# A change to a kernel

A Trainium2 kernel in raw Bass. Each change is traced through the code before it is run; then its result is given, and at the end why.

## The inputs

From the reference program:

~~~python
D_MODEL = 1024
BATCH = 1
SEQ = 512
DEPTH = 1
HEAD_DIM = 64
RWKV_HEADS = 8
RWKV_DIM = RWKV_HEADS * HEAD_DIM
LORA_W = 64
LORA_A = 64
LORA_G = 128
RWKV_COLS = 3 * RWKV_DIM + LORA_W + LORA_A + LORA_G
ATTN_PATTERNS = ((128, 1), (512, 4), (2048, 16))
ATTN_HEADS_PER_GROUP = 4
ATTN_HEADS = ATTN_HEADS_PER_GROUP * len(ATTN_PATTERNS)
ATTN_DIM = ATTN_HEADS * HEAD_DIM
ATTN_COLS = 3 * ATTN_DIM
ATTN_OUT_DIM = ATTN_HEADS_PER_GROUP * HEAD_DIM
ROT_DIM = HEAD_DIM // 4
ROPE_THETA = 500000.0
N_BRANCH = 2
IN_COLS = RWKV_COLS + ATTN_COLS + N_BRANCH * D_MODEL
MOE_GROUPS = 4
EXPERTS_PER_GROUP = 8
N_EXPERTS = MOE_GROUPS * EXPERTS_PER_GROUP
TOP_K_INNER = 2
D_EXPERT = D_MODEL // 2
MOE_BLOCK = 128
NORM_EPS = 1e-6
GN_EPS = 64e-5
DEPTH_2 = 2
CHUNK = 64
N_HEADS_A = 8
N_IDX_HEADS = 8
D_IDX = 64
TOPK_MAX = 256
Q_BLOCK = 128
N_HEADS_B = 8
N_PAST_CHUNKS = 8
BAND = (N_PAST_CHUNKS + 1) * CHUNK
REL_LO = -(CHUNK - 1)
REL_HI = 256
N_REL = REL_HI - REL_LO + 1
EPS = 1e-6
def setup_inputs(seed=0):
    out = dict(first_inputs(seed))
    for name, value in second_inputs(seed + 1).items():
        if name != "x":
            out[name + "_2"] = value
    return out
def setup_inputs(seed=0):
    import zlib
    import numpy as np
    out = dict(_drawn_inputs(seed))
    spreads = {}
    factors = {'gn_w': 2.832,
     'q_norm_g': 8.0,
     'k_norm_g': 8.0,
     'b_merge': 4.344,
     'b_router_group': 4.395,
     'b_router_expert': 3.527,
     'g_mix_2': 8.0,
     'b_in_2': 7.071,
     'qn_a_2': 8.0,
     'kn_a_2': 8.0,
     'qn_b_2': 8.0,
     'kn_b_2': 8.0,
     'rel_bias_2': 8.0,
     'g_ffn_2': 6.74}
    for name, (base, spread) in spreads.items():
        noise = np.random.default_rng([zlib.crc32(name.encode()), seed]).standard_normal(out[name].shape)
        drawn = base * np.exp(spread * noise) if base else spread * noise
        out[name] = jnp.asarray(drawn.astype(out[name].dtype))
    for name, factor in factors.items():
        out[name] = (out[name] * factor).astype(out[name].dtype)
    return out
~~~

## The kernel

This version passes the check below. Parts that the changes do not touch are left out, as marked.

~~~python
from contextlib import ExitStack
import numpy as np
import concourse.bass as bass
from concourse import mybir
F32 = mybir.dt.float32
I32 = mybir.dt.int32
ALU = mybir.AluOpType
ACT = mybir.ActivationFunctionType
AX = mybir.AxisListType.X
NEG = -1e30
SENT = -3e38
EPS = 1e-6
COLS = {}
# ... lines 14 to 18 left out
    COLS[_name] = (_n, _w)
    _n += _w
NCOLS = _n
CONS = {}
# ... lines 23 to 29 stand in the diff
def constants():
    c = np.zeros((128, NCONS), np.float32)
    def put(name, v):
        o, w = CONS[name]
        c[:, o:o + w] = v
# ... lines 35 to 50 left out
    put("OL", (r > t) & ~same)
    put("reset", (np.arange(512)[None, :] % 64 != 0) * 1.0)
# ... lines 53 to 58 stand in the diff
    toe = np.stack([np.where(x, 0.0, NEG) for x in m], 1).astype(np.float32).reshape(128, 3 * 896)
    return c, toe
# ... lines 61 to 65 left out
        self.sem, self.q, self.seen = sem, [], {}
# ... lines 67 to 74 left out
def wait(eng, deps):
    for sem, v in flat(deps):
        if eng.seen.get(id(sem), 0) < v:
            eng.seen[id(sem)] = v
            eng.q.append(lambda e, s=sem, v=v: e.wait_ge(s.h, v) and None)
def op(eng, fn, *deps):
    wait(eng, deps)
    eng.sem.v += 1
    eng.q.append(lambda e: fn(e).then_inc(eng.sem.h, 1))
    return (eng.sem, eng.sem.v)
def program(nc, T, out, dbg=None):
# ... lines 86 to 90 left out
    PE, V, A, G, SP = (Engine(newsem()) for _ in range(5))
    TOP = 52000
    arena = ctx.enter_context(nc.sbuf_tensor("arena", [128, TOP], F32))
    psum = ctx.enter_context(nc.psum_tensor("psum", [128, 8, 512], F32))
    pos = [0]
    def al(*shape):
        n = int(np.prod(shape))
        a = arena[:, pos[0]:pos[0] + n]
        pos[0] += n
        assert pos[0] <= TOP, pos[0]
        if len(shape) == 2:
            a = a.rearrange("p (a b) -> p a b", a=shape[0])
        if len(shape) == 3:
            a = a.rearrange("p (a b c) -> p a b c", a=shape[0], b=shape[1])
        return a
    def v(fn, *deps):
        return op(V, fn, (V.sem, V.sem.v), *deps)
    def s(fn, *deps):
        return op(A, fn, (A.sem, A.sem.v), *deps)
    def mm(items, *deps):
        def fn(e):
            for o, l, r, a, b in items:
                i = e.matmul(o, l, r, start=a, stop=b)
            return i
        return op(PE, fn, *deps)
    def tp(items, *deps):
        def fn(e):
            for o, i_ in items:
                i = e.transpose(o, i_, ident)
            return i
        return op(PE, fn, *deps)
    def dma(eng, sem, o, i, *deps):
        wait(eng, deps)
        sem.v += 16
        eng.q.append(lambda e: e.dma_start(o, i).then_inc(sem.h, 16))
        return (sem, sem.v)
    def barrier():
        pts = [(x.sem, x.sem.v) for x in (PE, V, A, G)]
        for x in (PE, V, A, G):
            wait(x, pts)
    free = [None] * 8
    turn = [0]
    held = set()
    def bank():
        while turn[0] % 8 in held:
            turn[0] += 1
        i = turn[0] % 8
        turn[0] += 1
        return i, psum[:, i, :], free[i]
    NW = 3
    ring = al(NW, 4096)
# ... lines 142 to 149 stand in the diff
        return i, view, t
    cpool = [newsem(16) for _ in range(12)]
    cturn = [0]
    def small(o, i, *deps):
        dma(G, cpool[cturn[0]], o, i, *deps)
    def load_done():
        c = cpool[cturn[0]]
        cturn[0] = (cturn[0] + 1) % len(cpool)
        n = cpool[cturn[0]]
        wait(G, [(n, n.v)])
        return (c, c.v)
    def small1(o, i, *deps):
        small(o, i, *deps)
        return load_done()
    def tt(o, a, b, f, *deps):
        return v(lambda e: e.tensor_tensor(o, a, b, f), *deps)
    def ts(o, a, s1, s2, f1, f2=None, *deps):
        if f2 is None:
            return v(lambda e: e.tensor_scalar(o, a, s1, s2, f1), *deps)
        return v(lambda e: e.tensor_scalar(o, a, s1, s2, f1, f2), *deps)
    def stt(o, a, sc, b, f1, f2, *deps):
        return v(lambda e: e.scalar_tensor_tensor(out=o, in0=a, scalar=sc, in1=b, op0=f1, op1=f2), *deps)
    def act(o, a, f, *deps, **kw):
        return s(lambda e: e.activation(o, a, f, **kw), *deps)
    def red(o, a, f, *deps):
        return v(lambda e: e.tensor_reduce(o, a, AX, f), *deps)
    def cp(o, a, *deps):
        return v(lambda e: e.tensor_copy(o, a), *deps)
    def acp(o, a, *deps):
        return s(lambda e: e.activation(o, a, ACT.Copy), *deps)
    M, AD, SU, MX = ALU.mult, ALU.add, ALU.subtract, ALU.max
    con = al(NCONS)
    colb = al(NCOLS)
    X = al(4, 1024)
    hT = al(8, 512)
# ... lines 185 to 187 left out
    C0 = load_done()
    def K(name, lo=0, hi=None):
        o, w = CONS[name]
        return con[:, o + lo:o + (w if hi is None else hi)]
# ... lines 192 to 197 stand in the diff
    def bci(a, w):
        return a.unsqueeze(2).to_broadcast([a.shape[0], a.shape[1], w])
    def rsqrt(o, a, scale, eps, *deps):
        ts(o, a, scale, eps, M, AD, *deps)
        act(o, o, ACT.Sqrt, (V.sem, V.sem.v))
        return v(lambda e: e.reciprocal(o, o), (A.sem, A.sem.v))
    def norm_T(scale, shift, *deps):
# ... lines 205 to 213 left out
        for k in range(8):
            i, b, f = bank()
            p = tp([(b[:, t * 128:(t + 1) * 128], xn[:, t, k * 128:(k + 1) * 128]) for t in range(4)], q, f, C0)
            if shift is None:
                free[i] = ts(hT[:, k, :], b, scale(k), None, M, None, p)
            else:
                free[i] = ts(hT[:, k, :], b, scale(k), shift(k), M, AD, p)
        pos[0] = m
        return (V.sem, V.sem.v)
    def gemm_T(src, w, evac, *deps):
        nk = src.shape[0] // 128
        sl, W, t = wload(src, nk, w)
        for cb in range(w // 128):
            i, b, f = bank()
            p = mm([(b, W[:, k, cb * 128:(cb + 1) * 128], hT[:, k, :], k == 0, k == nk - 1) for k in range(nk)],
                   t, f, *deps)
            free[i] = evac(cb, b, p)
        wfree[sl] = (PE.sem, PE.sem.v)
    def gemm_N(XT, src, w, evac, *deps):
        nk = src.shape[0] // 128
        sl, W, t = wload(src, nk, w)
        for tb in range(4):
            i, b, f = bank()
            p = mm([(b[:, 0:w], XT[:, k, tb * 128:(tb + 1) * 128], W[:, k, :], k == 0, k == nk - 1)
                    for k in range(nk)], t, f, *deps)
            free[i] = evac(tb, b[:, 0:w], p)
        wfree[sl] = (PE.sem, PE.sem.v)
    flip = [0]
    def evac_copy(o, b, p):
        flip[0] ^= 1
        return acp(o, b, p) if flip[0] else cp(o, b, p)
    def allpts():
        return [(V.sem, V.sem.v), (A.sem, A.sem.v)]
    def rope_tables(posi):
        cs = al(4, 8)
        sn = al(4, 8)
# ... lines 250 to 273 left out
        pos[0] = m
# ... lines 275 to 287 left out
        pos[0] = m
# ... lines 289 to 301 left out
        pos[0] = m
    def transpose_heads(Z, n, OT, *deps):
        for j in range(n):
# ... lines 305 to 358 stand in the diff
        if name in D:
            small(D[name] if dst is None else dst(D[name]), ap, (PE.sem, PE.sem.v), allpts())
            done = load_done()
# ... lines 362 to 368 stand in the diff
    m_raw = pos[0]
    U = al(14, 514)
    om = al(14)
    v(lambda e: e.memset(U, 0.0))
    zero = (V.sem, V.sem.v)
    c0 = 0
# ... lines 375 to 382 left out
    for j in range(14):
        ts(US[:, j, :], U[:, j, 1:513], om[:, j:j + 1], None, M, None, (A.sem, A.sem.v))
        stt(US[:, j, :], U[:, j, 0:512], mup[:, j:j + 1], US[:, j, :], M, AD)
        stt(US[:, j, :], U[:, j, 2:514], mun[:, j:j + 1], US[:, j, :], M, AD)
    barrier()
    pos[0] = m_raw
    lora = al(2, 512)
# ... lines 390 to 392 left out
    omka = al(4)
# ... lines 394 to 401 left out
    LD = load_done()
    act(US[0:64, 12, :], US[0:64, 12, :], ACT.Tanh)
    act(US[:, 13, :], US[:, 13, :], ACT.Sigmoid)
    xready = (A.sem, A.sem.v)
    ka = colb[:, COLS["ka"][0]:COLS["ka"][0] + 4]
    ts(omka, ka, -1.0, 1.0, M, AD)
    ist = K("ist")
    hp = [slice(0, 64), slice(64, 128)]
    def c3(a):
        return a.rearrange("p (c t) -> p c t", t=64)
    def each(o, l, r, *deps):
        items = []
        for c in range(8):
            cc = slice(c * 64, c * 64 + 64)
            for h in hp:
# ... lines 417 to 422 stand in the diff
        kk = al(512)
        t1 = al(512)
        t2 = al(512)
        kds = al(512)
        Vn = al(512)
# ... lines 428 to 431 left out
        q = act(t2, b, ACT.Sqrt, p, (V.sem, V.sem.v))
        free[i] = q
        ts(t2, t2, 1e-12, None, MX, None, q)
        v(lambda e: e.reciprocal(t2, t2))
# ... lines 436 to 526 stand in the diff
        i, b, f = bank()
        p = mm([(b[hp[h], c:c + 1], t1[hp[h], c * 64:c * 64 + 64], col("rk", pr)[hp[h], :], True, True)
                for c in range(8) for h in range(2)], q, f)
        free[i] = cp(bon, b[:, 0:8], p)
        yb = []
        for d in range(2):
            i, b, f = bank()
            held.add(i)
            yb.append((i, b))
            wait(PE, [f])
# ... lines 537 to 544 stand in the diff
                Sc, Sn = st[d][:, step % 2, :], st[d][:, (step + 1) % 2, :]
# ... lines 546 to 553 stand in the diff
                    q = cp(SA[d], U1[:, cc], (PE.sem, PE.sem.v))
                items = []
# ... lines 556 to 561 left out
                if step < 7:
                    i, b, f = bank()
# ... lines 564 to 576 stand in the diff
            free[yb[d][0]] = q
            held.discard(yb[d][0])
# ... lines 579 to 595 left out
        free[i] = q = tt(Y, Y, b, M, p)
        i, b, f = bank()
# ... lines 598 to 609 stand in the diff
    Z = al(4, 1536)
    gq = al(64)
    gk = al(64)
    small(gq, T["q_norm_g"].to_broadcast([128, 64]))
    small(gk, T["k_norm_g"].to_broadcast([128, 64]))
    cs, sn = rope_tables(T["pos1"])
    for n in range(5):
        w = 512 if n < 4 else 256
        def ev(tb, b, p, n=n, w=w):
            if n < 3:
                return evac_copy(Z[:, tb, n * 512:n * 512 + w], b, p)
# ... lines 621 to 633 stand in the diff
    jobs = []
    for hh in range(4):
        for tb in range(4):
            pieces = []
            qs = None
            for g in range(3):
                hd = g * 4 + hh
                hs = hp[hd % 2]
                lo, hi = (max(tb - 1, 0), min(tb + 2, 4)) if g == 0 else (0, 4)
# ... lines 643 to 703 stand in the diff
    def merge(XTa, wa, ga, ba, XTb, wb, gb, bb, wo, post):
        m = pos[0]
# ... lines 706 to 708 left out
        for half in range(4):
# ... lines 710 to 712 left out
            for cb in range(2):
                d = half * 2 + cb
                cs_ = slice(cb * 128, cb * 128 + 128)
                for n in range(2):
                    i, b, f = bank()
                    p = mm([(b, Wg[n][:, k, cs_], hT[:, k, :], k == 0, k == 7) for k in range(8)], tg, f)
                    q = act(g[:, n, :], b, ACT.Sigmoid, p, (V.sem, V.sem.v), bias=(ba, bb)[n](d))
# ... lines 720 to 728 left out
            wfree[slg] = wfree[slw] = (PE.sem, PE.sem.v)
        q = (V.sem, V.sem.v)
        for n in range(2):
            gemm_N(mT, wo[:, n * 512:(n + 1) * 512], 512, lambda tb, b, p, n=n: post(tb, n, b, p), q)
# ... lines 733 to 739 stand in the diff
            view = ring[:, i, at:at + nk * w].rearrange("p (k n) -> p k n", k=nk)
            t = dma(SP, wsem[i], view, src.rearrange("(k p) n -> p k n", p=128), wfree[i])
            views.append(view)
            at += nk * w
# ... lines 744 to 750 stand in the diff
    pos[0] = persistent
# ... lines 752 to 763 left out
    free[i] = tt(lg, b[:, 0:144].rearrange("p (a b) -> p a b", a=4), bc(br, 4), AD, p)
# ... lines 765 to 780 left out
    fm = al(4)
# ... lines 782 to 790 left out
    e1 = al(4, 32)
# ... lines 792 to 819 left out
    pos[0] = m_moe
# ... lines 821 to 837 left out
    for e_ in range(32):
# ... lines 839 to 842 left out
        wfree[sg] = wfree[su] = (PE.sem, PE.sem.v)
        q = (V.sem, V.sem.v)
        sd, Wd, td = wload(T["w_down"][0, e_], 4, 1024)
        for tb in range(4):
            for n in range(2):
# ... lines 848 to 850 left out
                xs = X[:, tb, n * 512:(n + 1) * 512]
                free[i] = stt(xs, b, gate[:, tb, e_:e_ + 1], xs, M, AD, p)
        ard[u] = p
        wfree[sd] = p
# ... lines 855 to 885 stand in the diff
            for hb in range(2):
                i, b, f = bank()
                for j in range(4):
                    q = ts(dg, ident, mod[:, at + hb * 4 + j:at + hb * 4 + j + 1], None, M, None,
# ... lines 890 to 1025 stand in the diff
                q = tt(gx, b, gt[:, n_, n * 512:(n + 1) * 512], M, p)
                xs = X[:, tb, n * 512:(n + 1) * 512]
# ... lines 1028 to 1032 left out
        hq = norm_T(lambda k: scf[:, k:k + 1], lambda k: mod[:, 24 + k:25 + k], allpts())
# ... lines 1034 to 1036 left out
        for n in range(6):
# ... lines 1038 to 1040 left out
            if n == 0:
                wait(PE, [hq])
            ffn_up(aT2, n * 4, Wg, Wu, w // 128, gs, tg, tu, None)
            wfree[sg] = wfree[su] = (PE.sem, PE.sem.v)
# ... lines 1045 to 1079 left out
    for L in range(2):
# ... lines 1081 to 1099 left out
    T = {k: nc.dram_tensor(f"in_{k}", x.shape, mybir.dt.from_np(x.dtype), kind="ExternalInput").ap()
         for k, x in arrays.items()}
# ... lines 1102 to 1107 left out
~~~

## The check

Each version is built for the chip and then run in the instruction-level simulator with its race detector on. The run must end, and the outputs must be finite and agree with the reference within bounds. A version can fail by a data race, a semaphore race, a deadlock, NaN or inf, wrong values, a read of memory that it has not written, or a refusal by the build. The simulator fills memory that was never written with NaN and refuses most reads of bytes that still belong to an earlier tile. The race detector takes semaphore waits and drains, with what follows from them, as order. Queue order serves between TensorE's matmuls and transposes, except in the row-tile case below; on another engine it does not order a compute instruction's write after an earlier compute instruction's read, whatever the distance. It also counts as data races, when nothing orders them, two engines on one PSUM bank and 32-partition quadrant, reads included; two matmuls from different row tiles of one tiling mode into one bank and quadrant; and two Pool instructions in which different Q7 cores both read or both write the same 16 partitions, the cores being counted from each operand's start partition. A wait on an engine's compute instruction covers its earlier compute instructions. Most reads of SBUF or PSUM bytes last written under another tensor's name are refused, padding included.

## Change 1, to the kernel above

~~~diff
--- before.py
+++ after.py
@@ -23,7 +23,7 @@
 _n = 0
 for _name, _w in [("ident", 128), ("ones", 128), ("blk", 128), ("ist", 64), ("US", 64), ("LS", 64), ("UI", 64),
                   ("LI", 64), ("DU", 64), ("DL", 64), ("OU", 64), ("OL", 64), ("reset", 512), ("invf", 8),
-                  ("chunk", 128)]:
+                  ("chunk", 128), ("before", 128), ("tok", 4)]:
     CONS[_name] = (_n, _w)
     _n += _w
 NCONS = _n
@@ -53,6 +53,8 @@
     half = np.arange(8, dtype=np.float32)
     put("invf", (np.float32(500000.0) ** (-(half * np.float32(2.0 / 16)))).astype(np.float32)[None, :])
     put("chunk", np.where((p < 64) & (q >= 64), NEG, 0.0))
+    put("before", p < q)
+    put("tok", p + 128 * np.arange(4)[None, :])
     rel = p - (np.arange(896)[None, :] - 384)
     a = np.abs(rel)
     m = [(a <= 64), (a <= 256) & (a % 4 == 0), (a <= 1024) & (a % 16 == 0)]
@@ -142,8 +144,9 @@
     wsem = [newsem(16) for _ in range(NW)]
     wfree = [None] * NW
     wturn = [0]
+    nring = [NW]
     def wload(src, nk, w):
-        i = wturn[0] % NW
+        i = wturn[0] % nring[0]
         wturn[0] += 1
         view = ring[:, i, 0:nk * w].rearrange("p (k n) -> p k n", k=nk)
         t = dma(SP, wsem[i], view, src.rearrange("(k p) n -> p k n", p=128), wfree[i])
@@ -192,6 +195,9 @@
     def col(name, i):
         return colb[:, COLS[name][0] + i:COLS[name][0] + i + 1]
     ident = K("ident")
+    cact = al(8)
+    mods = al(96)
+    arow = al(512)
     persistent = pos[0]
     def bc(a, n):
         return a.unsqueeze(1).to_broadcast([a.shape[0], n, a.shape[1]])
@@ -305,54 +311,71 @@
             i, b, f = bank()
             p = tp([(b[:, t * 128:(t + 1) * 128], Z[:, t, j * 128:(j + 1) * 128]) for t in range(4)], f, C0, *deps)
             free[i] = evac_copy(OT[:, j, :], b, p)
+    def transpose_pad(Z, n, OT, *deps):
+        z = op(G, lambda e: e.memset(OT, 0.0), *deps)
+        for j in range(n):
+            i, b, f = bank()
+            p = tp([(b[:, t * 128:(t + 1) * 128], Z[:, t, j * 128:(j + 1) * 128]) for t in range(4)], f, C0, *deps)
+            q1 = acp(OT[0:64, 2 * j, :], b[0:64, :], p, z)
+            q2 = cp(OT[64:128, 2 * j + 1, :], b[64:128, :], p, z)
+            free[i] = [q1, q2]
+        return [q1, q2]
     def attention(jobs, wmax, *deps):
         m = pos[0]
-        NB = 2
-        S = al(NB, wmax)
-        PT = al(NB, wmax)
-        nm = al(NB, 1)
-        l = al(NB, 1)
-        st = [dict() for _ in jobs]
-        sfree = [None] * NB
-        pfree = [None] * NB
+        NS, NP = 3, 2
+        S = al(NS, wmax)
+        PT = al(NP, wmax)
+        nm = al(NS, 1)
+        l = al(NS, 1)
+        n_ = len(jobs)
+        e_done = [None] * n_
+        wid = [0] * n_
+        ptd = [None] * n_
+        read = [None] * NS
+        pv = [None] * NP
         def scores(n):
-            qT, pieces, o = jobs[n]
-            u = n % NB
+            pieces, o, half = jobs[n]
+            u = n % NS
             at = 0
-            for kT, fill, vs in pieces:
-                w = kT.shape[-1]
+            for qt, kt, fill, vs in pieces:
+                w = kt.shape[-1]
                 i, b, f = bank()
-                p = mm([(b[:, 0:w], qT, kT, True, True)], f, *deps)
-                free[i] = fill(S[:, u, at:at + w], b[:, 0:w], [p, sfree[u]])
+                p = mm([(b[:, 0:w], qt, kt, True, True)], f, *deps)
+                free[i] = fill(S[:, u, at:at + w], b[:, 0:w], [p, read[u]])
                 at += w
-            st[n]["w"] = at
+            wid[n] = at
             q = v(lambda e: e.tensor_reduce(nm[:, u, :], S[:, u, 0:at], AX, MX, negate=True))
-            st[n]["e"] = act(S[:, u, 0:at], S[:, u, 0:at], ACT.Exp, q, bias=nm[:, u, :], accum_out=l[:, u, :])
-        def rest(n):
-            qT, pieces, o = jobs[n]
-            u = n % NB
-            w = st[n]["w"]
-            vs = [x for _, _, c in pieces for x in c]
-            q = None
+            e_done[n] = act(S[:, u, 0:at], S[:, u, 0:at], ACT.Exp, q, bias=nm[:, u, :], accum_out=l[:, u, :])
+        def turn_(n):
+            u, up = n % NS, n % NP
+            w = wid[n]
+            v(lambda e: e.reciprocal(l[:, u, :], l[:, u, :]), e_done[n])
+            q = ts(S[:, u, 0:w], S[:, u, 0:w], l[:, u, :], None, M)
+            ptd[n] = []
             for at in range(0, w, 512):
                 e_ = min(at + 512, w)
                 i, b, f = bank()
-                p = tp([(b[:, x - at:x - at + 128], S[:, u, x:x + 128]) for x in range(at, e_, 128)], f, st[n]["e"])
-                free[i] = q = evac_copy(PT[:, u, at:e_], b[:, 0:e_ - at], [p, pfree[u]])
-            sfree[u] = p
+                p = tp([(b[:, x - at:x - at + 128], S[:, u, x:x + 128]) for x in range(at, e_, 128)], f, q)
+                free[i] = acp(PT[:, up, at:e_], b[:, 0:e_ - at], p, pv[up])
+                ptd[n].append(free[i])
+            read[u] = p
+        def out_(n):
+            pieces, o, half = jobs[n]
+            up = n % NP
+            vs = [x for pc in pieces for x in pc[3]]
+            nv = len(vs)
             i, b, f = bank()
-            nv = len(vs)
-            p = mm([(b[:, 0:64], PT[:, u, j * 128:(j + 1) * 128], vs[j], j == 0, j == nv - 1) for j in range(nv)],
-                   f, allpts())
-            pfree[u] = p
-            v(lambda e: e.reciprocal(l[:, u, :], l[:, u, :]))
-            free[i] = ts(o, b[:, 0:64], l[:, u, :], None, M, None, p)
-            sfree[u] = [sfree[u], free[i]]
-        for n in range(len(jobs) + 1):
-            if n < len(jobs):
+            p = mm([(b[half, 0:128], vs[j], PT[:, up, j * 128:(j + 1) * 128], j == 0, j == nv - 1)
+                    for j in range(nv)], f, ptd[n])
+            pv[up] = p
+            free[i] = evac_copy(o, b[half, 0:128], p)
+        for n in range(n_ + 2):
+            if n < n_:
                 scores(n)
-            if n:
-                rest(n - 1)
+            if 0 <= n - 1 < n_:
+                turn_(n - 1)
+            if n >= 2:
+                out_(n - 2)
         pos[0] = m
     D = dbg or {}
     def tap(name, ap, dst):
@@ -362,7 +385,39 @@
             for x in (PE, V, A, G):
                 wait(x, [done])
     h1 = norm_T(lambda k: col("norm1", k), None, C0)
+    cc_ = colb[:, COLS["c"][0]:COLS["c"][0] + 8]
+    q = act(cact, cc_, ACT.Sigmoid, C0)
+    cready = tt(cact, cact, cc_, M, q)
     w_in = T["w_in"][0]
+    def modulation():
+        i_m, bm, fm = bank()
+        held.add(i_m)
+        rfree = None
+        for L in range(2):
+            for n in range(12):
+                sl, W, t = wload(T["w_ada_2"][L][:, n * 512:(n + 1) * 512], 8, 512)
+                i, b, f = bank()
+                held.add(i)
+                for k in range(8):
+                    p = mm([(b[0:1, :], cact[:, k:k + 1], W[:, k, :], k == 0, k == 7)], t, f, cready)
+                    if k < 7:
+                        yield
+                wfree[sl] = p
+                held.discard(i)
+                free[i] = q = act(arow[0:1, :], b[0:1, :], ACT.Copy, p, rfree)
+                yield
+                c = L * 48 + n * 4
+                rfree = mm([(bm[:, c + j:c + j + 1], arow[0:1, j * 128:(j + 1) * 128], K("ones")[0:1, 0:1], True, True)
+                            for j in range(4)], q, fm)
+                yield
+        free[i_m] = cp(mods, bm[:, 0:96], rfree)
+        held.discard(i_m)
+        yield
+    filler = [None]
+    def work(n=1):
+        for _ in range(n):
+            if filler[0] is not None and next(filler[0], "end") == "end":
+                filler[0] = None
     yT = al(4, 512)
     m_rwkv = pos[0]
     US = al(14, 512)
@@ -417,6 +472,93 @@
                 rr = r[h, cc] if r.shape[1] == 512 else r[h, :]
                 items.append((o[h, cc], l[h, cc], rr, True, True))
         return mm(items, *deps)
+    nring[0] = 2
+    filler[0] = modulation()
+    xflat = X.rearrange("p a b -> p (a b)")
+    spare = [xflat[:, n * 512:(n + 1) * 512] for n in range(8)]
+    spare += [ring[:, 2, n * 512:(n + 1) * 512] for n in range(4)]
+    def prepare(pr, d, kk, t1, Vn, kds, vn_done, out):
+        rT, kT = US[:, pr, :], US[:, 4 + pr, :]
+        R, W1T, U1, MrbT, MrkT, Bn, Kn, e1 = out
+        if d == 0:
+            lw, cum, a, e3, Aa, Bb, Kt, An, MakT, Dm, Dt, Lt = (al(512) for _ in range(12))
+        else:
+            lw, cum, a, e3, Aa, Bb, Kt, An, MakT, Dm, Dt, Lt = spare
+        i, b, f = bank()
+        p = mm([(b, lora[0:64, d, pr * 128:(pr + 1) * 128], US[0:64, 12, :], True, True)], f, xready, LD)
+        q = act(lw, b, ACT.Sigmoid, p, (V.sem, V.sem.v), bias=col("wd0", 4 * d + pr))
+        free[i] = q
+        i, b, f = bank()
+        p = mm([(b, lora[64:128, d, pr * 128:(pr + 1) * 128], US[64:128, 12, :], True, True)], f)
+        q = act(a, b, ACT.Sigmoid, p, bias=col("ag0", 4 * d + pr))
+        free[i] = q
+        yield
+        ts(lw, lw, -float(np.exp(np.float64(-0.5))), None, M, None, q)
+        if d == 0:
+            q = v(lambda e: e.tensor_tensor_scan(cum, K("reset"), lw, 0.0, M, AD))
+        else:
+            q = v(lambda e: e.tensor_tensor_scan(cum[:, ::-1], K("reset"), lw[:, ::-1], 0.0, M, AD))
+        act(e1, cum, ACT.Exp, q)
+        q1 = act(e3, cum, ACT.Exp, scale=-1.0)
+        yield
+        q = tt(lw, cum, lw, SU, q1)
+        q2 = act(lw, lw, ACT.Exp, q)
+        ts(t1, a, col("ka", pr), omka[:, pr:pr + 1], M, AD, q1)
+        tt(t1, t1, kT, M)
+        if d == 0:
+            cp(kds, t1)
+        else:
+            tt(kds, kds, t1, AD)
+        yield
+        tt(Kt, t1, e3, M)
+        tt(t1, kk, a, M)
+        tt(Bb, t1, e3, M)
+        yield
+        tt(R, rT, e1, M)
+        ready = stt(Aa, kk, -1.0, lw, M, M, q2)
+        yield
+        nat = []
+        for o, x in ((An, Aa), (Bn, Bb), (Kn, Kt)):
+            i, b, f = bank()
+            p = each(b, x, ist, f, ready)
+            free[i] = acp(o, b, p)
+            nat.append(free[i])
+            yield
+        US_, UI_, DU_, DL_, OU_ = ("US", "UI", "DU", "DL", "OU") if d == 0 else ("LS", "LI", "DL", "DU", "OL")
+        def masked(o, l, r, name):
+            i, b, f = bank()
+            p = each(b, l, r, f, ready)
+            free[i] = tt(c3(o), c3(b), bc(K(name), 8), M, p)
+            return i, b, p
+        masked(MakT, Kt, Aa, US_)
+        yield
+        masked(MrbT, Bb, R, UI_)
+        yield
+        masked(MrkT, Kt, R, UI_)
+        yield
+        masked(Dm, Aa, Bb, DL_)
+        yield
+        i, b, p = masked(Dt, Bb, Aa, DU_)
+        last = free[i] = tt(c3(Lt), c3(b), bc(K(OU_), 8), M, p)
+        yield
+        R0 = lw
+        last = tt(c3(R0), c3(Dt), bc(ist, 8), AD)
+        def prod(o, l, r, add=None, *deps):
+            nonlocal last
+            i, b, f = bank()
+            p = each(b, l, r, f, last, *deps)
+            if add is None:
+                last = free[i] = cp(o, b, p)
+            else:
+                last = free[i] = tt(o, b, add, AD, p)
+        D2, Dt2, D4, Dt4 = cum, a, e3, Aa
+        QT, Gm, GT, H = Dt, D2, Dt2, D4
+        for args in ((Dt2, Dm, Dt), (D2, Dt, Dm), (R0, D2, R0, R0), (Dt4, D2, Dt2), (D4, Dt2, D2),
+                     (R0, D4, R0, R0), (Dm, Dt4, D4), (R0, Dm, R0, R0), (QT, R0, ist), (Gm, QT, Lt),
+                     (GT, Lt, QT), (H, GT, R0, R0), (Dt4, Gm, GT), (H, Dt4, H, H), (Kt, MakT, Vn, None, vn_done),
+                     (U1, H, Kt), (W1T, An, H, None, nat)):
+            prod(*args)
+            yield
     for pr in range(4):
         rT, kT, vT = US[:, pr, :], US[:, 4 + pr, :], US[:, 8 + pr, :]
         m_pr = pos[0]
@@ -436,91 +578,15 @@
         tt(kk, kk, t2, M)
         i, b, f = bank()
         p = each(b, vT, ist, f, (V.sem, V.sem.v))
-        free[i] = cp(Vn, b, p)
-        G_ = []
-        for d in range(2):
-            R, W1T, U1, MrbT, MrkT, Bn, Kn, e1 = (al(512) for _ in range(8))
-            m_d = pos[0]
-            lw, cum, a, e3, Aa, Bb, Kt, An, MakT = (al(512) for _ in range(9))
-            i, b, f = bank()
-            p = mm([(b, lora[0:64, d, pr * 128:(pr + 1) * 128], US[0:64, 12, :], True, True)], f, xready, LD)
-            q = act(lw, b, ACT.Sigmoid, p, (V.sem, V.sem.v), (PE.sem, PE.sem.v), bias=col("wd0", 4 * d + pr))
-            free[i] = q
-            i, b, f = bank()
-            p = mm([(b, lora[64:128, d, pr * 128:(pr + 1) * 128], US[64:128, 12, :], True, True)], f)
-            q = act(a, b, ACT.Sigmoid, p, bias=col("ag0", 4 * d + pr))
-            free[i] = q
-            ts(lw, lw, -float(np.exp(np.float64(-0.5))), None, M, None, q)
-            if d == 0:
-                q = v(lambda e, cum=cum, lw=lw: e.tensor_tensor_scan(cum, K("reset"), lw, 0.0, M, AD))
-            else:
-                q = v(lambda e, cum=cum, lw=lw: e.tensor_tensor_scan(cum[:, ::-1], K("reset"), lw[:, ::-1],
-                                                                     0.0, M, AD))
-            act(e1, cum, ACT.Exp, q)
-            q1 = act(e3, cum, ACT.Exp, scale=-1.0)
-            q = tt(lw, cum, lw, SU, q1)
-            q2 = act(lw, lw, ACT.Exp, q)
-            ts(t1, a, col("ka", pr), omka[:, pr:pr + 1], M, AD, q1)
-            tt(t1, t1, kT, M)
-            if d == 0:
-                cp(kds, t1)
-            else:
-                tt(kds, kds, t1, AD)
-            tt(Kt, t1, e3, M)
-            tt(t1, kk, a, M)
-            tt(Bb, t1, e3, M)
-            tt(R, rT, e1, M)
-            q = stt(Aa, kk, -1.0, lw, M, M, q2)
-            for o, x in ((An, Aa), (Bn, Bb), (Kn, Kt)):
-                i, b, f = bank()
-                p = each(b, x, ist, f, q)
-                free[i] = evac_copy(o, b, p)
-            US_, LS_, UI_, DU_, DL_, OU_ = (("US", "LS", "UI", "DU", "DL", "OU") if d == 0
-                                            else ("LS", "US", "LI", "DL", "DU", "OL"))
-            def masked(o, l, r, name):
-                i, b, f = bank()
-                p = each(b, l, r, f, q)
-                free[i] = tt(c3(o), c3(b), bc(K(name), 8), M, p)
-                return i, b, p
-            Dm, Dt, Lt = al(512), al(512), al(512)
-            masked(MakT, Kt, Aa, US_)
-            masked(MrbT, Bb, R, UI_)
-            masked(MrkT, Kt, R, UI_)
-            masked(Dm, Aa, Bb, DL_)
-            i, b, p = masked(Dt, Bb, Aa, DU_)
-            free[i] = tt(c3(Lt), c3(b), bc(K(OU_), 8), M, p)
-            R0 = lw
-            qd = tt(c3(R0), c3(Dt), bc(ist, 8), AD)
-            ba = allpts()
-            def prod(o, l, r, add=None):
-                i, b, f = bank()
-                p = each(b, l, r, f, allpts())
-                if add is None:
-                    free[i] = cp(o, b, p)
-                else:
-                    free[i] = tt(o, b, add, AD, p)
-            D2, Dt2, D4, Dt4 = cum, a, e3, Aa
-            wait(V, [(A.sem, A.sem.v), (PE.sem, PE.sem.v)])
-            prod(Dt2, Dm, Dt)
-            prod(D2, Dt, Dm)
-            prod(R0, D2, R0, R0)
-            prod(Dt4, D2, Dt2)
-            prod(D4, Dt2, D2)
-            prod(R0, D4, R0, R0)
-            prod(Dm, Dt4, D4)
-            prod(R0, Dm, R0, R0)
-            QT, Gm, GT, H = Dt, D2, Dt2, D4
-            prod(QT, R0, ist)
-            prod(Gm, QT, Lt)
-            prod(GT, Lt, QT)
-            prod(H, GT, R0, R0)
-            prod(Dt4, Gm, GT)
-            prod(H, Dt4, H, H)
-            prod(Kt, MakT, Vn)
-            prod(U1, H, Kt)
-            prod(W1T, An, H)
-            pos[0] = m_d
-            G_.append((R, W1T, U1, MrbT, MrkT, Bn, Kn, e1))
+        free[i] = vn_done = acp(Vn, b, p)
+        G_ = [[al(512) for _ in range(8)] for _ in range(2)]
+        m_d = pos[0]
+        chains = [prepare(pr, d, kk, (t1, t2)[d], Vn, kds, vn_done, G_[d]) for d in range(2)]
+        while chains:
+            for g in list(chains):
+                if next(g, "end") == "end":
+                    chains.remove(g)
+        pos[0] = m_d
         bon = al(8)
         Y = al(512)
         q = tt(t1, rT, kds, M)
@@ -537,8 +603,10 @@
         st = [al(2, 64) for _ in range(2)]
         sp_ = [al(64) for _ in range(2)]
         SA = [al(64) for _ in range(2)]
+        sready = [None, None]
         for step in range(8):
             for d in range(2):
+                work(2)
                 R, W1T, U1, MrbT, MrkT, Bn, Kn, e1 = G_[d]
                 c = step if d == 0 else 7 - step
                 cc = slice(c * 64, c * 64 + 64)
@@ -546,8 +614,9 @@
                 pe_ = c * 64 + (63 if d == 0 else 0)
                 if step:
                     i, b, f = bank()
-                    p = mm([(b[h, 0:64], W1T[h, cc], Sc[h, :], True, True) for h in hp], f, allpts())
+                    p = mm([(b[h, 0:64], W1T[h, cc], Sc[h, :], True, True) for h in hp], f, sready[d])
                     free[i] = q = tt(SA[d], b[:, 0:64], U1[:, cc], AD, p)
+                    work()
                     if step < 7:
                         ts(sp_[d], Sc, e1[:, pe_:pe_ + 1], None, M)
                 else:
@@ -564,13 +633,13 @@
                     for h in hp:
                         items.append((b[h, 0:64], Kn[h, cc], Vn[h, cc], True, False))
                         items.append((b[h, 0:64], Bn[h, cc], SA[d][h, :], False, True))
-                    p = mm(items, f, q, allpts())
+                    p = mm(items, f, q, sready[d])
                     if step:
-                        free[i] = stt(Sn, b[:, 0:64], e1[:, pe_:pe_ + 1], sp_[d], M, AD, p)
+                        free[i] = sready[d] = stt(Sn, b[:, 0:64], e1[:, pe_:pe_ + 1], sp_[d], M, AD, p)
                     else:
-                        free[i] = ts(Sn, b[:, 0:64], e1[:, pe_:pe_ + 1], None, M, None, p)
+                        free[i] = sready[d] = ts(Sn, b[:, 0:64], e1[:, pe_:pe_ + 1], None, M, None, p)
                 else:
-                    p = mm(items, q, allpts())
+                    p = mm(items, q, sready[d])
         cp(Y, yb[0][1], p)
         q = tt(Y, Y, yb[1][1], AD)
         for d in range(2):
@@ -598,12 +667,17 @@
         p = each(b, Y, ist, f, q)
         free[i] = cp(yT[:, pr, :], b, p)
         pos[0] = m_pr
+    work(1000)
     barrier()
+    nring[0] = NW
+    wfree[2] = [allpts(), (PE.sem, PE.sem.v)]
     pos[0] = m_rwkv
+    small(X, T["x"][0].rearrange("(t p) d -> p t d", p=128))
+    xload = load_done()
     tap("yrT", yT, None)
     oT = al(2, 512)
     m_at = pos[0]
-    qT = al(6, 512)
+    qT = al(12, 512)
     kT = al(6, 512)
     Zv = al(4, 768)
     m_z = pos[0]
@@ -621,13 +695,15 @@
             return evac_copy(Zv[:, tb, (n - 3) * 512:(n - 3) * 512 + w], b, p)
         gemm_N(hT, w_in[:, 1792 + n * 512:1792 + n * 512 + w], w, ev, h1)
     wait(V, [(A.sem, A.sem.v)])
-    for Zh, g, OT in ((Z[:, :, 0:768], gq, qT), (Z[:, :, 768:1536], gk, kT)):
+    for Zh, g in ((Z[:, :, 0:768], gq), (Z[:, :, 768:1536], gk)):
         head_norm(Zh, 12, g)
         head_rope(Zh, 12, cs, sn)
-        transpose_heads(Zh, 6, OT, (V.sem, V.sem.v))
+        if g is gq:
+            transpose_pad(Zh, 6, qT, (V.sem, V.sem.v))
+        else:
+            transpose_heads(Zh, 6, kT, (V.sem, V.sem.v))
     barrier()
     pos[0] = m_z
-    O = al(4, 256)
     toe = al(3, 896)
     small(toe, T["toe"].rearrange("p (a b) -> p a b", a=3))
     TL = load_done()
@@ -643,61 +719,11 @@
                 def fill(S, b, pt, g=g, tb=tb, lo=lo, hi=hi):
                     off = lo * 128 - 128 * tb + 384
                     return stt(S, b, 0.125, toe[:, g, off:off + (hi - lo) * 128], M, AD, pt, TL)
-                pieces.append((qT[hs, hd // 2, tb * 128:(tb + 1) * 128], kT[hs, hd // 2, lo * 128:hi * 128], fill,
+                pieces.append((qT[:, hd, tb * 128:(tb + 1) * 128], kT[:, hd // 2, lo * 128:hi * 128], fill,
                                [Zv[:, c, hd * 64:hd * 64 + 64] for c in range(lo, hi)]))
-            jobs.append((pieces, O[:, tb, hh * 64:hh * 64 + 64]))
-    def attention2(jobs, wmax, *deps):
-        m = pos[0]
-        NB = 2
-        S = al(NB, wmax)
-        PT = al(NB, wmax)
-        nm = al(NB, 1)
-        l = al(NB, 1)
-        n_ = len(jobs)
-        e_done = [None] * n_
-        wid = [0] * n_
-        read = [None] * NB
-        pv = [None] * NB
-        def scores(n):
-            pieces, o = jobs[n]
-            u = n % NB
-            at = 0
-            for qt, kt, fill, vs in pieces:
-                w = kt.shape[-1]
-                i, b, f = bank()
-                p = mm([(b[:, 0:w], qt, kt, True, True)], f, *deps)
-                free[i] = fill(S[:, u, at:at + w], b[:, 0:w], [p, read[u]])
-                at += w
-            wid[n] = at
-            q = v(lambda e: e.tensor_reduce(nm[:, u, :], S[:, u, 0:at], AX, MX, negate=True))
-            e_done[n] = act(S[:, u, 0:at], S[:, u, 0:at], ACT.Exp, q, bias=nm[:, u, :], accum_out=l[:, u, :])
-        def rest(n):
-            pieces, o = jobs[n]
-            u = n % NB
-            w = wid[n]
-            vs = [x for pc in pieces for x in pc[3]]
-            for at in range(0, w, 512):
-                e_ = min(at + 512, w)
-                i, b, f = bank()
-                p = tp([(b[:, x - at:x - at + 128], S[:, u, x:x + 128]) for x in range(at, e_, 128)], f, e_done[n])
-                free[i] = evac_copy(PT[:, u, at:e_], b[:, 0:e_ - at], [p, pv[u]])
-            read[u] = p
-            i, b, f = bank()
-            nv = len(vs)
-            p = mm([(b[:, 0:64], PT[:, u, j * 128:(j + 1) * 128], vs[j], j == 0, j == nv - 1) for j in range(nv)],
-                   f, allpts())
-            pv[u] = p
-            v(lambda e: e.reciprocal(l[:, u, :], l[:, u, :]), e_done[n])
-            free[i] = ts(o, b[:, 0:64], l[:, u, :], None, M, None, p)
-            read[u] = [read[u], free[i]]
-        for n in range(n_ + 1):
-            if n < n_:
-                scores(n)
-            if n:
-                rest(n - 1)
-        pos[0] = m
-    attention2(jobs, 1408)
-    transpose_heads(O, 2, oT, (V.sem, V.sem.v))
+            hs = hp[hh % 2]
+            jobs.append((pieces, oT[hs, hh // 2, tb * 128:(tb + 1) * 128], hs))
+    attention(jobs, 1408)
     barrier()
     pos[0] = m_at
     tap("oT", oT, None)
@@ -733,7 +759,7 @@
         barrier()
         pos[0] = m
     def wload_multi(parts, w):
-        i = wturn[0] % NW
+        i = wturn[0] % nring[0]
         wturn[0] += 1
         views, at = [], 0
         for src, nk in parts:
@@ -744,7 +770,7 @@
         return i, views, t
     def add_x(tb, n, b, p):
         xs = X[:, tb, n * 512:(n + 1) * 512]
-        return tt(xs, xs, b, AD, p)
+        return tt(xs, xs, b, AD, p, xload)
     merge(yT, T["w_rwkv_out"][0], w_in[:, 4096:5120], lambda d: col("bm", d),
           oT, T["w_attn_out"][0], w_in[:, 5120:6144], lambda d: col("bm", 8 + d), T["w_out"][0], add_x)
     tap("x1", X, lambda t: t.rearrange("(t p) d -> p t d", p=128))
@@ -855,31 +881,144 @@
     barrier()
     pos[0] = persistent
     tap("x2", X, lambda t: t.rearrange("(t p) d -> p t d", p=128))
-    cact = al(8)
-    cc_ = colb[:, COLS["c"][0]:COLS["c"][0] + 8]
-    q = act(cact, cc_, ACT.Sigmoid)
-    tt(cact, cact, cc_, M, q)
     cs, sn = rope_tables(T["pos2"])
     m_l = pos[0]
     for L in range(2):
         pos[0] = m_l
         mod = al(48)
-        i, b, f = bank()
-        held.add(i)
-        for n in range(12):
-            sl, W, t = wload(T["w_ada_2"][L][:, n * 512:(n + 1) * 512], 8, 512)
-            p = mm([(b[:, n * 4 + j:n * 4 + j + 1], W[:, k, j * 128:(j + 1) * 128], cact[:, k:k + 1],
-                     k == 0, k == 7) for j in range(4) for k in range(8)], t, f, allpts())
-            wfree[sl] = p
-        held.discard(i)
         bo = COLS[f"bada{L}"][0]
-        free[i] = tt(mod, b[:, 0:48], colb[:, bo:bo + 48], AD, p)
+        tt(mod, mods[:, L * 48:L * 48 + 48], colb[:, bo:bo + 48], AD)
         scm = al(8)
         scf = al(8)
         for o, at, g in ((scm, 8, "gmix"), (scf, 32, "gffn")):
             go = COLS[f"{g}{L}"][0]
             ts(o, mod[:, at:at + 8], 1.0, None, AD)
             tt(o, o, colb[:, go:go + 8], M)
+        hq = norm_T(lambda k: scm[:, k:k + 1], lambda k: mod[:, k:k + 1], allpts())
+        w2 = T["w_in_2"][L]
+        qiT = al(8, 512)
+        oaT, obT = qiT[:, 0:4, :], qiT[:, 4:8, :]
+        m_a = pos[0]
+        va = al(4, 64)
+        vb = al(4, 512)
+        qbT = al(8, 512)
+        kbT = al(4, 512)
+        qaT = al(8, 512)
+        kaT = al(512)
+        sel = al(4, 512)
+        m_b = pos[0]
+        kiT = al(512)
+        wi = al(4, 8)
+        Zq = al(4, 512)
+        Zk = al(4, 128)
+        br_ = al(512)
+        gn = al(4, 64)
+        for n, nm_ in enumerate(("qn_a_2", "kn_a_2", "qn_b_2", "kn_b_2")):
+            small(gn[:, n, :], T[nm_][L:L + 1].to_broadcast([128, 64]), hq)
+        load_done()
+        ks = al(4, 128)
+        chunk = K("chunk")
+        sc_ = al(3, 512)
+        r_ = al(2, 512)
+        m8 = al(8)
+        def selection():
+            rfree = [None, None]
+            rr = 0
+            v(lambda e: e.tensor_copy(sel[:, 0, 0:128], chunk))
+            for tb in range(1, 4):
+                w = (tb + 1) * 128
+                acc = sc_[:, tb - 1, 0:w]
+                for h in range(8):
+                    i, b, f = bank()
+                    p = mm([(b[:, 0:w], qiT[:, h, tb * 128:(tb + 1) * 128], kiT[:, 0:w], True, True)], f, ki_done)
+                    u = rr % 2
+                    rr += 1
+                    free[i] = q = act(r_[:, u, 0:w], b[:, 0:w], ACT.Relu, p, rfree[u])
+                    wc = wi[:, tb, h:h + 1]
+                    if h == 0:
+                        rfree[u] = ts(acc, r_[:, u, 0:w], wc, None, M, None, q)
+                    else:
+                        rfree[u] = stt(acc, r_[:, u, 0:w], wc, acc, M, AD, q)
+                    if h % 2:
+                        yield
+                tt(acc[:, w - 128:w], acc[:, w - 128:w], chunk, AD)
+                for _ in range(16):
+                    v(lambda e, acc=acc: e.max(m8, acc))
+                    v(lambda e, acc=acc: e.match_replace(acc, m8, acc, SENT))
+                    yield
+                ts(sel[:, tb, 0:w], acc, -2e38, NEG, ALU.is_gt, M)
+                yield
+        def project(c0, w, dst, background=0):
+            bt = small1(br_[:, 0:w], T["b_in_2"][L:L + 1, c0:c0 + w].to_broadcast([128, w]), (V.sem, V.sem.v))
+            own = (PE.sem, PE.sem.v)
+            def ev(tb, b, p):
+                q = tt(dst(tb), b, br_[:, 0:w], AD, p, bt, own, (A.sem, A.sem.v))
+                work(background)
+                return q
+            gemm_N(hT, w2[:, c0:c0 + w], w, ev, hq)
+        def two(Zs, OT):
+            for h in range(2):
+                q = v(lambda e, h=h: e.tensor_copy(Zk[:, :, 64 * h:64 * h + 64], Zs), (PE.sem, PE.sem.v))
+            transpose_heads(Zk, 1, OT.unsqueeze(1), q)
+        def done():
+            return (V.sem, V.sem.v)
+        project(640, 512, lambda tb: Zq[:, tb, :])
+        head_rope(Zq, 8, cs, sn)
+        transpose_pad(Zq, 4, qiT, done())
+        project(1152, 72, lambda tb: ks[:, tb, 0:72])
+        head_rope(ks[:, :, 0:64], 1, cs, sn)
+        ts(wi, ks[:, :, 64:72], float(64 ** -0.5 * 8 ** -0.5), None, M)
+        two(ks[:, :, 0:64], kiT)
+        ki_done = allpts()
+        filler[0] = selection()
+        project(0, 512, lambda tb: Zq[:, tb, :], 4)
+        head_norm(Zq, 8, gn[:, 0, :])
+        head_rope(Zq, 8, cs, sn)
+        transpose_pad(Zq, 4, qaT, done())
+        project(512, 128, lambda tb: ks[:, tb, :], 1)
+        cp(va, ks[:, :, 64:128])
+        head_norm(ks[:, :, 0:64], 1, gn[:, 1, :])
+        head_rope(ks[:, :, 0:64], 1, cs, sn)
+        two(ks[:, :, 0:64], kaT)
+        project(1224, 512, lambda tb: Zq[:, tb, :], 4)
+        head_norm(Zq, 8, gn[:, 2, :])
+        transpose_pad(Zq, 4, qbT, done())
+        project(1736, 512, lambda tb: Zq[:, tb, :], 4)
+        head_norm(Zq, 8, gn[:, 3, :])
+        transpose_heads(Zq, 4, kbT, done())
+        project(2248, 512, lambda tb: vb[:, tb, :], 4)
+        work(1000)
+        barrier()
+        pos[0] = m_b
+        bias = al(2, 512)
+        bt = [None, None]
+        bfree = [None, None]
+        def load_bias(h):
+            bt[h % 2] = small1(bias[:, h % 2, :], T["relb"][L, h], bfree[h % 2])
+        load_bias(0)
+        load_bias(1)
+        jobs = []
+        for h in range(8):
+            hs = hp[h % 2]
+            for tb in range(4):
+                w = (tb + 1) * 128
+                def fa(S, b, pt, tb=tb, w=w):
+                    return stt(S, b, 0.125, sel[:, tb, 0:w], M, AD, pt)
+                def fb(S, b, pt, tb=tb, w=w, h=h):
+                    if tb == 1 and 1 <= h < 7:
+                        load_bias(h + 1)
+                    q = stt(S, b, 0.125, bias[:, h % 2, 512 - w:512], M, AD, pt, bt[h % 2])
+                    bfree[h % 2] = q
+                    tt(S[:, w - 128:w], S[:, w - 128:w], chunk, AD)
+                    return q
+                qs = slice(tb * 128, (tb + 1) * 128)
+                jobs.append(([(qaT[:, h, qs], kaT[:, 0:w], fa, [va[:, c, :] for c in range(tb + 1)])],
+                             oaT[hs, h // 2, qs], hs))
+                jobs.append(([(qbT[:, h, qs], kbT[:, h // 2, 0:w], fb,
+                               [vb[:, c, h * 64:h * 64 + 64] for c in range(tb + 1)])], obT[hs, h // 2, qs], hs))
+        attention(jobs, 512)
+        barrier()
+        pos[0] = m_a
         gt = al(2, 1024)
         dg = al(128)
         for n, at in ((0, 16), (1, 40)):
@@ -890,136 +1029,6 @@
                            (PE.sem, PE.sem.v))
                     p = mm([(b[:, j * 128:(j + 1) * 128], K("ones"), dg, True, True)], q, f)
                 free[i] = cp(gt[:, n, hb * 512:(hb + 1) * 512], b, p)
-        hq = norm_T(lambda k: scm[:, k:k + 1], lambda k: mod[:, k:k + 1], allpts())
-        w2 = T["w_in_2"][L]
-        oaT = al(4, 512)
-        obT = al(4, 512)
-        m_a = pos[0]
-        va = al(4, 64)
-        vb = al(4, 512)
-        qbT = al(4, 512)
-        kbT = al(4, 512)
-        qaT = al(4, 512)
-        kaT = al(512)
-        sel = al(4, 512)
-        m_b = pos[0]
-        qiT = al(4, 512)
-        kiT = al(512)
-        wi = al(4, 8)
-        m_c = pos[0]
-        Zq = al(4, 512)
-        Zk = al(4, 128)
-        bi = al(1, 512)
-        br_ = al(512)
-        gn = al(4, 64)
-        for n, nm_ in enumerate(("qn_a_2", "kn_a_2", "qn_b_2", "kn_b_2")):
-            small(gn[:, n, :], T[nm_][L:L + 1].to_broadcast([128, 64]), (V.sem, V.sem.v))
-        GL = load_done()
-        def project(c0, w, dst):
-            bt = small1(br_[:, 0:w], T["b_in_2"][L:L + 1, c0:c0 + w].to_broadcast([128, w]), (V.sem, V.sem.v))
-            gemm_N(hT, w2[:, c0:c0 + w], w,
-                   lambda tb, b, p: tt(dst(tb), b, br_[:, 0:w], AD, p, bt, (PE.sem, PE.sem.v - 1),
-                                       (A.sem, A.sem.v)), hq)
-        def two(Zs, OT):
-            q = None
-            for h in range(2):
-                q = v(lambda e, h=h: e.tensor_copy(Zk[:, :, 64 * h:64 * h + 64], Zs), (PE.sem, PE.sem.v))
-            transpose_heads(Zk, 1, OT.unsqueeze(1), q)
-        ks = al(4, 128)
-        project(640, 512, lambda tb: Zq[:, tb, :])
-        head_rope(Zq, 8, cs, sn)
-        transpose_heads(Zq, 4, qiT, (V.sem, V.sem.v))
-        project(1152, 72, lambda tb: ks[:, tb, 0:72])
-        head_rope(ks[:, :, 0:64], 1, cs, sn)
-        ts(wi, ks[:, :, 64:72], float(64 ** -0.5 * 8 ** -0.5), None, M)
-        two(ks[:, :, 0:64], kiT)
-        project(0, 512, lambda tb: Zq[:, tb, :])
-        head_norm(Zq, 8, gn[:, 0, :])
-        head_rope(Zq, 8, cs, sn)
-        transpose_heads(Zq, 4, qaT, (V.sem, V.sem.v))
-        project(512, 128, lambda tb: ks[:, tb, :])
-        cp(va, ks[:, :, 64:128])
-        head_norm(ks[:, :, 0:64], 1, gn[:, 1, :])
-        head_rope(ks[:, :, 0:64], 1, cs, sn)
-        two(ks[:, :, 0:64], kaT)
-        project(1224, 512, lambda tb: Zq[:, tb, :])
-        head_norm(Zq, 8, gn[:, 2, :])
-        transpose_heads(Zq, 4, qbT, (V.sem, V.sem.v))
-        project(1736, 512, lambda tb: Zq[:, tb, :])
-        head_norm(Zq, 8, gn[:, 3, :])
-        transpose_heads(Zq, 4, kbT, (V.sem, V.sem.v))
-        project(2248, 512, lambda tb: vb[:, tb, :])
-        barrier()
-        pos[0] = m_c
-        chunk = K("chunk")
-        sc_ = al(2, 512)
-        r_ = al(2, 512)
-        m8 = al(8)
-        rr = 0
-        rfree = [None, None]
-        v(lambda e: e.tensor_copy(sel[:, 0, 0:128], chunk))
-        for tb in range(1, 4):
-            w = (tb + 1) * 128
-            acc = sc_[:, tb % 2, 0:w]
-            for h in range(8):
-                i, b, f = bank()
-                hs = hp[h % 2]
-                p = mm([(b[:, 0:w], qiT[hs, h // 2, tb * 128:(tb + 1) * 128], kiT[hs, 0:w], True, True)], f)
-                u = rr % 2
-                rr += 1
-                free[i] = q = act(r_[:, u, 0:w], b[:, 0:w], ACT.Relu, p, rfree[u])
-                wc = wi[:, tb, h:h + 1]
-                if h == 0:
-                    rfree[u] = ts(acc, r_[:, u, 0:w], wc, None, M, None, q)
-                else:
-                    rfree[u] = stt(acc, r_[:, u, 0:w], wc, acc, M, AD, q)
-            tt(acc[:, w - 128:w], acc[:, w - 128:w], chunk, AD)
-            for _ in range(16):
-                v(lambda e, acc=acc: e.max(m8, acc))
-                v(lambda e, acc=acc: e.match_replace(acc, m8, acc, SENT))
-            ts(sel[:, tb, 0:w], acc, -2e38, NEG, ALU.is_gt, M)
-        barrier()
-        pos[0] = m_b
-        O = al(4, 512)
-        jobs = []
-        for h in range(8):
-            hs = hp[h % 2]
-            for tb in range(4):
-                w = (tb + 1) * 128
-                def fill(S, b, pt, tb=tb, w=w):
-                    return stt(S, b, 0.125, sel[:, tb, 0:w], M, AD, pt)
-                jobs.append(([(qaT[hs, h // 2, tb * 128:(tb + 1) * 128], kaT[hs, 0:w], fill,
-                               [va[:, c, :] for c in range(tb + 1)])], O[:, tb, h * 64:h * 64 + 64]))
-        attention2(jobs, 512)
-        transpose_heads(O, 4, oaT, (V.sem, V.sem.v))
-        bias = al(2, 512)
-        jobs = []
-        bt = [None, None]
-        bfree = [None, None]
-        def load_bias(h):
-            bt[h % 2] = small1(bias[:, h % 2, :], T["relb"][L, h], bfree[h % 2])
-        bfree[0] = bfree[1] = [allpts(), (PE.sem, PE.sem.v)]
-        load_bias(0)
-        load_bias(1)
-        for h in range(8):
-            hs = hp[h % 2]
-            for tb in range(4):
-                w = (tb + 1) * 128
-                def fill(S, b, pt, tb=tb, w=w, h=h):
-                    if tb == 1 and 1 <= h < 7:
-                        load_bias(h + 1)
-                    q = stt(S, b, 0.125, bias[:, h % 2, 512 - w:512], M, AD, pt, bt[h % 2])
-                    bfree[h % 2] = q
-                    tt(S[:, w - 128:w], S[:, w - 128:w], chunk, AD)
-                    return q
-                jobs.append(([(qbT[hs, h // 2, tb * 128:(tb + 1) * 128], kbT[hs, h // 2, 0:w], fill,
-                               [vb[:, c, h * 64:h * 64 + 64] for c in range(tb + 1)])],
-                             O[:, tb, h * 64:h * 64 + 64]))
-        wait(V, [(PE.sem, PE.sem.v)])
-        attention2(jobs, 512)
-        transpose_heads(O, 4, obT, (V.sem, V.sem.v))
-        barrier()
-        pos[0] = m_a
         gx = al(512)
         def add_gated(n_):
             def post(tb, n, b, p):
~~~

### Trace

1. Hunks in order.
- CONS gains "before" and "tok" (132 columns), both filled by `put`.
- `wload` and `wload_multi` take the slot modulo `nring[0]`.
- `cact`, `mods`, `arow` become persistent (616 words).
- New `transpose_pad`: Pool memset, PE transposes into one bank, two evacuations; `attention` rewritten with NS=3, NP=2 and transposed output.
- `cact` computed early; generator `modulation` holds bank `i_m` and one more.
- `nring[0] = 2`; `spare` aliases X and ring slot 2; generator `prepare`, two chains interleaved.
- Step loop: `work`, and `sready` replaces `allpts()`.
- X reloaded (`xload`); `qT` grows to 12×512; `attention2` removed; `add_x` waits on `xload`.
- Second part: `mods` read, `selection` as filler, padded `qiT/qaT/qbT`, `gt` moved later.

2. Program order decides the first event within one engine's queue. Before RWKV: `act(cact, cc_, ACT.Sigmoid, C0)` waits on the constant load, and `tt(cact, cact, cc_, M, q)` waits on `q`. Both operands are SBUF and start at partition 0. Closed by `C0` and `q`.

3. `spare` for d == 1: eight pieces of X and four of `ring[:, 2]`. Are earlier readers finished? X is read in `norm_T`, ring slot 2 by the PE in the `w_in` gemms; the `barrier()` before `pos[0] = m_raw` orders PE, V, A and G after all of these. The weight DMA into slot 2 was waited on by its matmul. With `nring[0] = 2`, `modulation` loads only slots 0 and 1, guarded by `wfree`. All views belong to the single tensor "arena", so no foreign-name read arises. Closed.

4. Dropped wait in `prepare`: the old `act(lw, ...)` carried `(PE.sem, PE.sem.v)`; the new one has `p, (V.sem, V.sem.v)`. `p` is the newest PE instruction, and a wait on it covers the earlier ones. ScalarE writes of `a`, `e1`, `e3` follow on A after that wait, and `s` waits on A's own count. Closed by `p`.

5. Shared scratch: d=0 uses `t1`, d=1 uses `t2`. `t2` was last touched by V (`tt(kk, kk, t2, M)`), and `v` waits on V's own count each time. `kds`: in the third round d=0 runs `cp(kds, t1)` before d=1 runs `tt(kds, kds, t1, AD)`, list order 0 then 1. Correct.

6. Overwrites in the product chain. `Dt2 = a`, `D2 = cum`, `D4 = e3`: ScalarE reads `cum` in `act(e3, cum, ...)` = `q1`, and V waited on `q1` earlier. `R0 = lw`: A's `q2` waited on in `ready`. `Dt4 = Aa` and `Kt`: read only by PE before, and the V write waits on a later PE `p`. `An` is read by PE with `nat`; `Vn` with `vn_done`. Are `Bn`, `Kn` (ScalarE copies) ordered before the step loop without `allpts()`? `nat` holds all three copies and the last product `(W1T, An, H, None, nat)` makes PE wait for them. Closed.

7. Step loop. Step 0: `sready[d]` is None; `q = cp(SA[d], U1[:, cc], PE)` is a V instruction later than all product writes, so waiting on it covers `W1T`, `MrbT`, `R`. Step 3: `mm(... Sc ..., sready[d])` waits on the write of `Sn` from step 2; the write of `st[d][:, 0]` waits on its own `p`, later than PE's reads. Step 7: `mm(items, q, sready[d])`. Lines 556 to 561 are left out. No gap in the printed part.

8. `modulation` banks. Held: two `yb` banks, `i_m`, and `i`; four of eight remain, so `bank()` terminates. One accumulation group per bank for `b[0:1, :]`, k = 0..7; other groups open meanwhile lie in other banks. In `bm` each matmul has start and stop; the Trainium skill, "PSUM — Partial Sum Buffer", says a first matmul clears bits, not data, so the 96 columns survive until `cp(mods, bm[:, 0:96], rfree)`. `arow` rewrite waits on `rfree`. Yields: 24 × 9 + 1 = 217; per `pr` 32 + 14 = 46, four give 184, and `work(1000)` finishes the rest before `barrier()`. Closed.

9. X reload: `small(X, ...)` is issued on G after `barrier()`, which orders G after PE, V and A. `add_x` waits on `xload`. `wfree[2]` guards the next DMA into slot 2. Closed.

10. Space. Known part at the first attention projection: ring 12288, con 1416 (1284 + 132), X 4096, hT 4096, 616, yT 2048, oT 1024, qT 6144, kT 3072, Zv 3072, Z 6144, gq/gk 128, cs/sn 64: 44208 words of 52000. NCOLS and the scratch of `head_norm` are left out, so the total cannot be formed. RWKV: 24560 up to yT, US 7168, five vectors 2560, `G_` 8192, d=0 scratch 6144, lora 1024: 49648 plus left-out buffers. The old peak held 2560 + 8192 + 6144 as well, so growth is 132 + 616 = 748 words; the assert cannot be decided from the printed lines.

11. `transpose_pad(Zh, 6, qT, V)`, first call, j = 0. `z` is a Pool memset of SBUF `qT`, legal for that engine, after the barrier. `p = tp(...)` fills bank `i`, all 128 partitions. `q1 = acp(OT[0:64, 0, :], b[0:64, :], p, z)` runs on ScalarE; `q2 = cp(OT[64:128, 1, :], b[64:128, :], p, z)` on VectorE. Neither waits on the other. Is that two engines on one bank and quadrant? ScalarE reads quadrants 0 and 1, VectorE quadrants 2 and 3. The same skill page reports different quadrants of one bank as clean, and the check counts bank and quadrant together. `free[i] = [q1, q2]` guards reuse. Closed.

12. Same function, second part. `transpose_pad(Zq, 4, qaT, done())`: the memset waits only on V. For L = 0, `qaT` bytes were last used before a barrier. `qiT` memset for L = 1 follows barriers in `merge`; the FFN scratch readers on PE lie in left-out lines. Does `project(1152...)` matter for `Zq`? `project(0, ...)` writes `Zq` with `own`, the PE count after the transposes. Closed by `own`.

13. `attention`, trip order scores(n), turn_(n−1), out_(n−2). `S[:, u]` refill at n+3 waits on `read[u]`, set in turn_(n). `nm[u]` rewrite: V waited on `e_done[n]` in turn_(n). `l[u]` rewrite by A at n+3 waits on the V reduce `q`, later than the `ts` reading `l`. `PT[:, up]`: turn_(n) is emitted in trip n+1, out_(n−2) in trip n, so `pv[up]` is current. `out_`: output `b[half, 0:128]`, stationary `vs[j]` [128, 64], moving [128, 128]; output [64, 128] matches `oT[hs, ...]`. Zero-padded `qT[:, hd]` against `kT[:, hd // 2]` selects the right head. Space: S 4224 + PT 2816 + toe 2688 on 36 to 38 thousand words fits.

14. Second-part loads. `gn` DMAs wait on `hq`; `GL` was never a printed dependency; `load_done()` makes G wait on the next pool semaphore only. Is `gn` ordered before `head_norm`? `gn` uses `cpool[c]`, `bt` uses `cpool[c+1]`; V waits on `bt` only. The old code bound `GL` with no printed use either, and `head_norm` is left out. A full rotation of twelve loads does not occur before `head_norm(Zq, 8, gn[:, 0, :])`: three loads only. No printed line makes VectorE wait on the `gn` loads' own semaphore value.

15. `oaT, obT` alias `qiT`: last PE read in `selection`, finished by `work(1000)` and `barrier()`. `load_bias(h + 1)` in `fb` at tb == 1 waits on `bfree` of head h−1, tb = 3. `selection` filler inside `ev`: `bank()` calls come while `free[i]` of the current bank is unassigned; `work(4)` takes at most eight banks. First call, tb = 0, bank i: four yields need h = 0..7, eight `bank()` calls, turns i+1 … i+8. The eighth is bank i again, not held, with `free[i]` stale, because `ev` has not returned. Its matmul waits on the old `f` and `ki_done`, not on `q = tt(dst(tb), b, ...)`. PE does wait, at h = 0..6, on `free` of other banks, all older than `q`. So PE overwrites bank i unordered against VectorE's read of it, same bank and quadrants.

16. Weighing. Steps 2 to 13 close, apart from space margins that cannot be summed. Step 15 shows an unordered PE write against a VectorE read of one PSUM bank in `project(0, 512, ..., 4)`, L = 0, independent of schedule for the detector; step 14 would be the same class. A build assert on space would come earlier but is not shown. The forecast is a data race.

Verdict before the run: it fails with a data race (chance of passing: 6 in 100).

### Result

The version failed with a data race.

~~~text
PsumBankConflict: PSUM bank conflict (core 0): DVE READ(psum) and the earlier PE WRITE(psum) both use PSUM bank 3, partitions 0-31, and nothing orders them: the earlier instruction is PE instruction #8712 and engine DVE is only synchronized with PE instructions through #8704.
Prior Instruction I-9695 :  PE Matmult out=[dt.float32@psum_set+1536:[[4096, 128], [1, 256]]] in=[dt.float32@arena_set+42420:[[52000, 128], [1, 256]], dt.float32@arena_set+26932:[[52000, 128], [1, 128]]] start_tensor_calc=True stop_tensor_calc=True tile_size=(128, 128) tile_position=(0, 0)  update:S[s1]++1
Current Instruction I-17506 : DVE TensorTensor wait:S[s3]>=373 out=[dt.float32@arena_set+42964:[[52000, 128], [1, 512]]] in=[dt.float32@psum_set+1536:[[4096, 128], [1, 512]], dt.float32@arena_set+45524:[[52000, 128], [1, 512]]] op=AluOpType.add  update:S[s2]++1
~~~

## Trying a fix

Step 15 found this. PE #8712 is its eighth score matmul, eight past #8704, the projection matmul `p`; its 256 columns are `w` at `tb=1`. The DVE add into `Zq` reads bank 3. The repair must withhold the bank until `evac` returns and `free[i]` is set.

~~~diff
--- before.py
+++ after.py
@@ -243,5 +243,7 @@
             p = mm([(b[:, 0:w], XT[:, k, tb * 128:(tb + 1) * 128], W[:, k, :], k == 0, k == nk - 1)
                     for k in range(nk)], t, f, *deps)
+            held.add(i)
             free[i] = evac(tb, b[:, 0:w], p)
+            held.discard(i)
         wfree[sl] = (PE.sem, PE.sem.v)
     flip = [0]
~~~

While `evac` runs `work(background)`, `bank()` skips the projection's bank, so its next use carries the new `free[i]`. Seven banks stay available and no space is added. Every added wait points at an instruction already emitted, so a deadlock is unlikely. The printed `work` calls in the step loop come after `free[i]` is set. The risk left is a hidden fault in the rest of the second part, such as the order of the `gn` loads, though the passing version bound `GL` without a printed use. Chance of passing: 80 in 100.

The patched version passed the check.

The run confirms that reserving the bank until `free[i]` is set closes the fault, and that the check finds no other; the patched version was not run on a chip. The patch cures the fault: a bank's next user now waits on the projection's add. The background work stays inside `ev`; it gives up only one bank of the rotation, so `selection` has seven to use there. The try's sentence on the step loop holds for `free[i]`, but not for the two `yb` banks: their `free` entries are set only after that loop, so its `work` calls do come between a `bank()` and its `free` entry. Those two banks are held meanwhile, so `bank()` cannot return them.

## Why change 1 failed

The rule is the checker's: two engines on one PSUM bank and quadrant must be ordered. Before the change, `ev` issued only the add, so `free[i]` was assigned before any other `bank()` call, and the bank's next matmul waited on that add.

A chip is exposed too (not run): the matmul can overwrite the projection before or during the read, and the Trainium skill, "PSUM — Partial Sum Buffer", reports a collision error and wrong reads for such an overlap.

The trace in hindsight. Step 15 decided it, with the right cause.

Step 10 gives "24560 up to yT", which uses a `con` of 1416 words. That term is false: the `CONS` list is printed in full and sums to 1608 before the change and 1740 after it. The step's totals are therefore 324 words short: 24884, 44532 and 49972 in place of 24560, 44208 and 49648. The base of "36 to 38 thousand words" in step 13 is also low, at 38196 before `NCOLS`. Neither slip touches the verdict.

Steps 7, 10, 12 and 14 rested on left-out lines. The first run already settles the space doubt: it reached the second part, so the build assert held. The second doubt, `gn` in step 14, was left as it stood and the patched version passed, so the detector found those loads ordered, by lines not printed or by what follows from later waits; the pass alone does not prove the same for a chip.

To carry over. When background work that calls a round-robin `bank()` is moved into an evacuation callback, count its `bank()` calls against the number of unheld banks and check that the caller's bank is held, or its `free[i]` assigned, before the rotation returns to it.
